# Start-up load order and PE warm-up, first attention stack timing, early Exp table load, and softmax-merge engine split

A Trainium2 kernel in Tile, reviewed for correctness before it was run.

## The reference

~~~python
import math
import jax, jax.numpy as jnp
from jax import lax
import numpy as np
D_MODEL = 1024
BATCH = 1
SEQ = 1024
DEPTH = 1
HEAD_DIM = 64
HEADS_PER_GROUP = 8
DILATED_GROUPS = ((128, 1), (512, 4), (2048, 16))
N_GROUPS = len(DILATED_GROUPS)
N_ATTN_HEADS = N_GROUPS * HEADS_PER_GROUP
ATTN_W = N_ATTN_HEADS * HEAD_DIM
ATTN_OUT_W = HEADS_PER_GROUP * HEAD_DIM
BLOCK = 128
REL_BUCKETS = 32
REL_MAX_DISTANCE = 2048
CONV_CHANNELS = D_MODEL
CONV_WIDTH = 31
FFN_HIDDEN = -(-8 * D_MODEL // (3 * 256)) * 256
IN_W = 3 * ATTN_W + 2 * CONV_CHANNELS + 2 * D_MODEL
RMS_EPS = 1e-6
LN_EPS = 1e-5
NEG_INF = -1e30
kernel_name = "hybrid_dilated_attn_conformer_conv_gated_block"
def rms_norm(x, g):
    xf = x.astype(jnp.float32)
    y = xf * lax.rsqrt(jnp.mean(xf * xf, axis=-1, keepdims=True) + RMS_EPS)
    return (y * g.astype(jnp.float32)).astype(x.dtype)
def layer_norm(x, g, b):
    xf = x.astype(jnp.float32)
    mu = jnp.mean(xf, axis=-1, keepdims=True)
    xc = xf - mu
    y = xc * lax.rsqrt(jnp.mean(xc * xc, axis=-1, keepdims=True) + LN_EPS)
    return (y * g.astype(jnp.float32) + b.astype(jnp.float32)).astype(x.dtype)
def rel_bucket(dist):
    max_exact = REL_BUCKETS // 2
    d = jnp.maximum(dist, 0)
    df = jnp.maximum(d, 1).astype(jnp.float32)
    large = max_exact + (jnp.log(df / max_exact) / math.log(REL_MAX_DISTANCE / max_exact)
                         * (REL_BUCKETS - max_exact)).astype(jnp.int32)
    large = jnp.minimum(large, REL_BUCKETS - 1)
    return jnp.where(d < max_exact, d, large)
def dilated_group_attention(q, k, v, bias_tab, window, dilation):
    B, S, H, Dh = q.shape
    span = window // dilation
    L = S // dilation
    nb = -(-L // BLOCK)
    Lp = nb * BLOCK
    n_prev = -(-span // BLOCK)
    kb_len = (n_prev + 1) * BLOCK
    def to_sub(t, front):
        t = t.reshape(B, L, dilation, H, Dh).transpose(0, 2, 1, 3, 4)
        return jnp.pad(t, ((0, 0), (0, 0), (front, Lp - L), (0, 0), (0, 0)))
    qb = to_sub(q, 0).reshape(B, dilation, nb, BLOCK, H, Dh)
    def band(t):
        tb = to_sub(t, n_prev * BLOCK).reshape(B, dilation, nb + n_prev, BLOCK, H, Dh)
        return jnp.concatenate([tb[:, :, j:j + nb] for j in range(n_prev + 1)], axis=3)
    kb, vb = band(k), band(v)
    a = jnp.arange(BLOCK, dtype=jnp.int32)[:, None]
    c = jnp.arange(kb_len, dtype=jnp.int32)[None, :]
    offset = a - c + n_prev * BLOCK
    bias = bias_tab[rel_bucket(offset * dilation)].astype(jnp.float32).transpose(2, 0, 1)
    kj = (jnp.arange(nb, dtype=jnp.int32)[:, None, None] - n_prev) * BLOCK + c[None]
    valid = (offset >= 0) & (offset <= span) & (kj >= 0)
    s = jnp.einsum('brnqhd,brnkhd->brnhqk', qb, kb).astype(jnp.float32) * (Dh ** -0.5) + bias
    s = jnp.where(valid[:, None], s, NEG_INF)
    lse = jax.nn.logsumexp(s, axis=-1)
    p = jnp.exp(s - lse[..., None])
    o = jnp.einsum('brnhqk,brnkhd->brnqhd', p, vb.astype(jnp.float32))
    o = o.reshape(B, dilation, Lp, H, Dh)[:, :, :L].transpose(0, 2, 1, 3, 4).reshape(B, S, H, Dh)
    lse = lse.transpose(0, 1, 2, 4, 3).reshape(B, dilation, Lp, H)[:, :, :L]
    lse = lse.transpose(0, 2, 1, 3).reshape(B, S, H)
    return o, lse
def dilated_attention_mixer(q, k, v, rel_bias_table, w_attn_out):
    B, S = q.shape[0], q.shape[1]
    outs, lses = [], []
    for g, (window, dilation) in enumerate(DILATED_GROUPS):
        tab = rel_bias_table[:, g * HEADS_PER_GROUP:(g + 1) * HEADS_PER_GROUP]
        o_g, lse_g = dilated_group_attention(q[:, :, g], k[:, :, g], v[:, :, g], tab, window, dilation)
        outs.append(o_g)
        lses.append(lse_g)
    alpha = jax.nn.softmax(jnp.stack(lses, axis=0), axis=0)
    o = jnp.einsum('gbsh,gbshd->bshd', alpha, jnp.stack(outs, axis=0))
    o = o.reshape(B, S, ATTN_OUT_W).astype(w_attn_out.dtype)
    return o @ w_attn_out
def conformer_conv_mixer(glu_in, b_glu, w_dw, b_dw, g_ln, b_ln, w_conv_out, b_conv_out):
    h = glu_in + b_glu
    u, gate = jnp.split(h, 2, axis=-1)
    u = u * jax.nn.sigmoid(gate)
    u = lax.conv_general_dilated(
        u, w_dw.reshape(CONV_WIDTH, 1, CONV_CHANNELS).astype(u.dtype),
        window_strides=(1,), padding=[(CONV_WIDTH - 1, 0)],
        dimension_numbers=('NWC', 'WIO', 'NWC'),
        feature_group_count=CONV_CHANNELS) + b_dw
    u = jax.nn.silu(layer_norm(u, g_ln, b_ln))
    return u @ w_conv_out + b_conv_out
def swiglu_ffn(h, w_ffn_in, w_ffn_out):
    gate, up = jnp.split(h @ w_ffn_in, 2, axis=-1)
    return (jax.nn.silu(gate) * up) @ w_ffn_out
def setup_inputs(seed: int = 0) -> dict:
    key = jax.random.key(seed)
    ks = jax.random.split(key, 20)
    f32 = jnp.float32
    def nrm(k, shape, scale):
        return jax.random.normal(k, shape, f32) * scale
    def gain(k, shape):
        return 1.0 + 0.05 * jax.random.normal(k, shape, f32)
    return {
        "x": jax.random.normal(ks[0], (BATCH, SEQ, D_MODEL), f32),
        "rel_bias_table": nrm(ks[1], (REL_BUCKETS, N_ATTN_HEADS), 0.2),
        "g_pre_mix": gain(ks[2], (DEPTH, D_MODEL)),
        "w_in": nrm(ks[3], (DEPTH, D_MODEL, IN_W), D_MODEL ** -0.5),
        "b_glu": nrm(ks[4], (DEPTH, 2 * CONV_CHANNELS), 0.02),
        "w_dw": nrm(ks[5], (DEPTH, CONV_WIDTH, CONV_CHANNELS), CONV_WIDTH ** -0.5),
        "b_dw": nrm(ks[6], (DEPTH, CONV_CHANNELS), 0.02),
        "g_conv_ln": gain(ks[7], (DEPTH, CONV_CHANNELS)),
        "b_conv_ln": nrm(ks[8], (DEPTH, CONV_CHANNELS), 0.02),
        "w_conv_out": nrm(ks[9], (DEPTH, CONV_CHANNELS, D_MODEL), CONV_CHANNELS ** -0.5),
        "b_conv_out": nrm(ks[10], (DEPTH, D_MODEL), 0.02),
        "w_attn_out": nrm(ks[11], (DEPTH, ATTN_OUT_W, D_MODEL), ATTN_OUT_W ** -0.5),
        "w_mix_out": nrm(ks[12], (DEPTH, D_MODEL, D_MODEL), D_MODEL ** -0.5),
        "g_post_mix": gain(ks[13], (DEPTH, D_MODEL)),
        "g_pre_ffn": gain(ks[14], (DEPTH, D_MODEL)),
        "w_ffn_in": nrm(ks[15], (DEPTH, D_MODEL, 2 * FFN_HIDDEN), D_MODEL ** -0.5),
        "w_ffn_out": nrm(ks[16], (DEPTH, FFN_HIDDEN, D_MODEL), FFN_HIDDEN ** -0.5),
        "g_post_ffn": gain(ks[17], (DEPTH, D_MODEL)),
    }
def reference(x, rel_bias_table, g_pre_mix, w_in, b_glu, w_dw, b_dw, g_conv_ln, b_conv_ln,
              w_conv_out, b_conv_out, w_attn_out, w_mix_out, g_post_mix, g_pre_ffn,
              w_ffn_in, w_ffn_out, g_post_ffn):
    B, S, D = x.shape
    for l in range(DEPTH):
        h = rms_norm(x, g_pre_mix[l])
        z = h @ w_in[l]
        q, k, v, glu_in, z_ga, z_gc = jnp.split(
            z, np.cumsum([ATTN_W, ATTN_W, ATTN_W, 2 * CONV_CHANNELS, D_MODEL]).tolist(), axis=-1)
        shp = (B, S, N_GROUPS, HEADS_PER_GROUP, HEAD_DIM)
        y_attn = dilated_attention_mixer(q.reshape(shp), k.reshape(shp), v.reshape(shp),
                                         rel_bias_table, w_attn_out[l])
        y_conv = conformer_conv_mixer(glu_in, b_glu[l], w_dw[l], b_dw[l], g_conv_ln[l],
                                      b_conv_ln[l], w_conv_out[l], b_conv_out[l])
        merged = jax.nn.sigmoid(z_ga) * y_attn + jax.nn.sigmoid(z_gc) * y_conv
        x = x + rms_norm(merged @ w_mix_out[l], g_post_mix[l])
        h = rms_norm(x, g_pre_ffn[l])
        x = x + rms_norm(swiglu_ffn(h, w_ffn_in[l], w_ffn_out[l]), g_post_ffn[l])
    return x
_drawn_inputs = setup_inputs
def setup_inputs(seed=0):
    import zlib
    import numpy as np
    out = dict(_drawn_inputs(seed))
    spreads = {}
    factors = {'b_glu': 3.046, 'b_conv_ln': 3.637}
    for name, (base, spread) in spreads.items():
        noise = np.random.default_rng([zlib.crc32(name.encode()), seed]).standard_normal(out[name].shape)
        drawn = base * np.exp(spread * noise) if base else spread * noise
        out[name] = __import__('jax').numpy.asarray(drawn.astype(out[name].dtype))
    for name, factor in factors.items():
        out[name] = (out[name] * factor).astype(out[name].dtype)
    return out
~~~

## The kernel before

This version passed the check below.

Parts that the change does not touch are left out, as marked.

~~~python
from contextlib import ExitStack
from collections import deque
import math
import concourse.bass as bass
import concourse.tile as tile
from concourse import mybir
from concourse._compat import with_exitstack
F32 = mybir.dt.float32
F32R = mybir.dt.float32r
AF = mybir.ActivationFunctionType
OP = mybir.AluOpType
AX = mybir.AxisListType
T = 1024
D = 1024
KT = 8
H = 512
FF = 2816
FT = FF // 128
TAPS = 31
DILS = (1, 4, 8)
SPAN = 128
NEG = -1e30
RMS_EPS = 1e-6
ROOT = 1 / 32
LN_EPS = 1e-5
RV, RU = 0.42, 0.8
LD, PC = 2, (18, 20, 26)
FIRST = 4
LATE = 1
EARLY = 1
PLAIN = 2
LAST = 5
NSLOT = 42
NRING = 3
NHALF = 11
C_PRE, C_BU, C_BG, C_DW, C_BDW = 0, 8, 16, 24, 24 + 8 * TAPS
C_GLN = C_BDW + 8
C_BLN, C_BCO, C_POST, C_PREF, C_POSTF = (C_GLN + 8 * (i + 1) for i in range(5))
NPAR = C_POSTF + 8
def f(ap):
    return ap.bitcast(F32)
class Build:
    def __init__(self, ctx, tc, aps):
        self.tc, self.nc = tc, tc.nc
        self.__dict__.update(aps)
        self.small = ctx.enter_context(tc.tile_pool(name="small", bufs=1))
        self.pool = ctx.enter_context(tc.tile_pool(name="big", bufs=1))
        self.pctx = None
        self.dram = ctx.enter_context(tc.tile_pool(name="dr", bufs=1, space=bass.MemoryType.DRAM))
# ... lines 50 to 55 left out
    def slot(self, dt=F32, shape=None):
        self.uid += 1
        return self.pool.tile(shape or [128, 1024], dt, tag="b", bufs=NSLOT, name=f"b{self.uid}")
    def ring(self):
        self.uid += 1
        return self.pool.tile([128, 1024], F32, tag="d", bufs=NRING, name=f"d{self.uid}")
    def half(self, dt=F32):
        self.uid += 1
        return self.pool.tile([128, 512], dt, tag="c", bufs=NHALF, name=f"c{self.uid}")
    def banks(self, **tags):
# ... lines 66 to 69 left out
        self.psum = self.pctx.enter_context(self.tc.tile_pool(
            name=f"ps{self.uid}", bufs=1, space=bass.MemoryType.PSUM, reuse_waits="tile"))
        self.tags = tags
    def bank(self, tag="g"):
        self.uid += 1
        return self.psum.tile([128, 512], F32, tag=tag, bufs=self.tags[tag], name=f"p{self.uid}")
    def tiny(self, n, tag, bufs):
        self.uid += 1
        return self.small.tile([128, n], F32, tag=tag, bufs=bufs, name=f"{tag}{self.uid}")
# ... lines 79 to 82 left out
    ticks, conv_sums = 0, False
    def later(self, n, step):
        self.plan.setdefault(self.ticks + n, []).append(step)
    def tick(self):
# ... lines 87 to 118 left out
    PIECE = 3
# ... lines 120 to 204 left out
    def weights(self, i):
        J = self.jobs
# ... lines 207 to 225 left out
    def pair(self, i):
        J = self.jobs
# ... lines 228 to 267 left out
    def winograd(self, W, T, f11, f12, f21, f22):
        nc = self.nc
        X, Z = self.bank(), self.bank()
# ... lines 271 to 275 left out
        Z = x1 = None
        self.prod(X, W["S2"], T["T2"], False, False)
        nc.scalar.copy(x2, X)
        V = self.bank()
        if rest:
            rest()
        self.prod(V, W["S1"], T["T1"], True, False)
        nc.scalar.copy(v1, V)
        if self.sums:
# ... lines 285 to 289 left out
        v1 = None
        self.prod(V, W["S4"], T["B22"], False, True)
        if rest:
            rest()
        rest = f12(V, x2)
        V = x2 = None
        self.prod(X, W["A22"], T["T4"], False, True)
        if rest:
            rest()
        f21(X)
    def quarter_sums(self, B, blocks):
        nc = self.nc
        T = {n: [] for n in ("T1", "T2", "T3", "T4")}
# ... lines 303 to 306 left out
        for i in range(4):
            b11, b12, b22 = B[0][i], B[1][i], B[1][i + 4]
            t1 = self.half()
            nc.vector.tensor_tensor(t1, b11, b12, op=OP.subtract)
            nc.vector.scalar_tensor_tensor(b11, t1, -1.0, b22, op0=OP.mult, op1=OP.subtract)
# ... lines 312 to 325 left out
    def rstd(self, acc, n, eps_col, gap=3):
        nc = self.nc
        nt = n // 128
        ps = self.bank("s")
        for t in range(nt):
            nc.tensor.matmul(ps[:, t:t + 1], acc[:, t * 128:(t + 1) * 128], self.mean_col,
                             start=True, stop=True)
        st = self.tiny(8, "st", 2)
        rs = self.tiny(8, "rs", 2)
        nc.scalar.activation(st[:, :nt], ps[:, :nt], AF.Sqrt, bias=eps_col)
        nc.vector.reciprocal(rs[:, :nt], st[:, :nt])
        nc.vector.tensor_tensor(st[:, :nt], rs[:, :nt], rs[:, :nt], op=OP.mult)
        nc.vector.scalar_tensor_tensor(st[:, :nt], ps[:, :nt], eps_col, st[:, :nt], op0=OP.add, op1=OP.mult)
        nc.vector.tensor_scalar(st[:, :nt], st[:, :nt], -0.5, 1.5, op0=OP.mult, op1=OP.add)
        nc.vector.tensor_tensor(rs[:, :nt], rs[:, :nt], st[:, :nt], op=OP.mult)
        yield gap
        out = []
        for b in range(0, nt, 4):
            pb = self.bank("s")
            for t in range(b, min(nt, b + 4)):
                nc.tensor.transpose(pb[:, (t - b) * 128:(t - b + 1) * 128],
                                    rs[:, t:t + 1].to_broadcast([128, 128]), self.ident)
            out.append(pb)
        return out
    def consts(self):
        nc = self.nc
        self.ident = self.small.tile([128, 128], F32, name="ident")
        nc.gpsimd.dma_start(self.ident, self.p_ident)
        self.mean_col = self.small.tile([128, 1], F32, name="mean_col")
        nc.vector.memset(self.mean_col, 1.0 / D)
        self.eps_rms = self.small.tile([128, 1], F32, name="eps_rms")
        nc.vector.memset(self.eps_rms, RMS_EPS)
        self.eps_ln = self.small.tile([128, 1], F32, name="eps_ln")
        nc.vector.memset(self.eps_ln, LN_EPS)
        warm = self.tiny(1, "warm", 1)
        nc.scalar.activation(warm, self.eps_ln, AF.Square)
    def col(self, c):
        return self.par[:, c:c + 1]
    def bias_lines(self):
        nc = self.nc
        self.rep = []
        def load(g):
            oh = self.slot()
            nc.sync.dma_start(oh[0:33, :384], self.p_onehot[g])
            return oh
        nxt = load(0)
        tab = self.half()
        nc.gpsimd.memset(tab[32:33, :24], 1.0)
        nc.gpsimd.dma_start(tab[0:32, :24], self.p_tab)
        yield 10
        for g in range(3):
            oh, nxt = nxt, load(g + 1) if g < 2 else None
            ps = self.bank()
            nc.tensor.matmul(ps[0:8, :384], tab[0:33, g * 8:(g + 1) * 8], oh[0:33, :384],
                             start=True, stop=True)
            yield 1
            nc.scalar.copy(oh[64:72, :384], ps[0:8, :384])
            line = self.dram.tile([8, 384], F32, name=f"line{g}")
            nc.sync.dma_start(line, oh[64:72, :384])
            rep = self.dram.tile([8, 128, 384], F32, name=f"rep{g}")
            yield 10
            nc.sync.dma_start(rep, bass.AP(tensor=line.tensor, offset=line.offset,
                                           ap=[[384, 8], [0, 128], [1, 384]]))
            self.rep.append(rep)
            yield 14
    def bias_tile(self, g, hp):
        nc = self.nc
        bt = self.half()
        rep = self.rep[g]
        base = rep.offset + 2 * hp * 128 * 384
        nc.sync.dma_start(bt.rearrange("p (h c) -> p h c", h=2),
                          bass.AP(tensor=rep.tensor, offset=base + 127,
                                  ap=[[383, 128], [128 * 384, 2], [1, 256]]))
        return bt
    def start(self, jobs):
        nc = self.nc
        n = len(jobs)
        xs = [self.slot() for _ in range(KT)]
        for i in jobs:
            self.raw[i] = self.slot()
        self.sent = self.queued = jobs[-1] + 1
        self.gains = self.small.tile([128, 8], F32, name="gains")
        nc.scalar.dma_start(self.gains, self.p_par[:, C_PRE:C_PRE + 8])
        w = [(self.raw[i], self.jobs[i][0]) for i in jobs]
        nc.sync.dma_start(w[0][0][:, :256], w[0][1][:, :256])
        nc.sync.dma_start(xs[0][:, :H], self.xT[0][:, :H])
        nc.scalar.dma_start(xs[0][:, H:], self.xT[0][:, H:])
        self.consts()
        for x, d in w[1:]:
            nc.sync.dma_start(x[:, :256], d[:, :256])
        nc.sync.dma_start(xs[1], self.xT[1])
        for x, d in w:
            nc.sync.dma_start(x[:, 256:], d[:, 256:])
        w = x = None
        for kt in range(2, KT):
            nc.sync.dma_start(xs[kt], self.xT[kt])
        self.par = self.small.tile([128, NPAR], F32, name="par")
        nc.gpsimd.dma_start(self.par, self.p_par)
        banks = [[self.bank() for _ in range(2)] for _ in range(n)]
        W = [(self.slot(F32R), self.slot(F32R)) for _ in range(n)]
        self.hH, self.hL, acc = [], [], None
        def weight_parts(i, kt):
            s = slice(kt * 128, (kt + 2) * 128)
            wh, wl = W[i]
            nc.scalar.copy(wh[:, s], self.raw[jobs[i]][:, s])
            nc.vector.tensor_tensor(wl[:, s], self.raw[jobs[i]][:, s], f(wh[:, s]), op=OP.subtract)
        def square(kt):
            q = self.slot()
            nc.scalar.activation(q, xs[kt], AF.Square)
            if acc is not None:
                nc.vector.tensor_tensor(q, q, acc, op=OP.add)
            return q
        weight_parts(0, 0)
        for kt in range(KT):
            hi, lo = self.slot(F32R), self.slot(F32R)
            for s in (slice(0, H), slice(H, T)) if kt == 0 else (slice(0, T),):
                nc.scalar.activation(hi[:, s], xs[kt][:, s], AF.Copy, scale=self.gains[:, kt:kt + 1])
                nc.vector.scalar_tensor_tensor(lo[:, s], xs[kt][:, s], self.gains[:, kt:kt + 1], f(hi[:, s]),
                                               op0=OP.mult, op1=OP.subtract)
            if kt % 2 == 0:
                for i in range(n):
                    if kt or i:
                        weight_parts(i, kt)
            if kt:
                acc = square(kt - 1)
            self.hH.append(hi)
            self.hL.append(lo)
        acc = square(KT - 1)
        for i in jobs:
            del self.raw[i]
        self.load_ahead(jobs[-1] + 2)
        self.queue_split(jobs[-1] + 2)
        norm = self.rstd(acc, T, self.eps_rms)
        pb = None
        for kt in range(KT):
            s = slice(kt * 128, (kt + 1) * 128)
            for i in range(n):
                for a, b in ((W[i][0], self.hH), (W[i][0], self.hL), (W[i][1], self.hH)):
                    for hf in range(2):
                        nc.tensor.matmul(banks[i][hf], a[:, s], b[kt][:, hf * H:(hf + 1) * H],
                                         start=kt == 0 and a is W[i][0] and b is self.hH,
                                         stop=kt == KT - 1 and a is W[i][1])
                self.tick()
            if kt == KT - 3:
                next(norm)
            if kt == KT - 2:
                try:
                    next(norm)
                except StopIteration as e:
                    pb = e.value
        self.rs = self.slot()
        for hf in range(2):
            nc.scalar.copy(self.rs[:, hf * H:(hf + 1) * H], pb[hf])
        self.xs = xs
        return banks
    def renorm(self):
        nc = self.nc
        nh, nl = [], []
        for kt in range(KT + 1):
            if kt < KT:
                nh.append(self.slot(F32R))
                x = self.xs[kt]
                nc.vector.scalar_tensor_tensor(x, x, self.gains[:, kt:kt + 1], self.rs, op0=OP.mult, op1=OP.mult)
                nc.scalar.copy(nh[kt], x)
                yield 1
            if kt:
                nl.append(self.slot(F32R))
                nc.vector.tensor_tensor(nl[-1], self.xs[kt - 1], f(nh[kt - 1]), op=OP.subtract)
                yield 2
        self.new = nh, nl
# ... lines 496 to 498 left out
    def gate_out(self, j, sg, hf, ps, raw):
        nc = self.nc
        s = sg[:, hf * H:(hf + 1) * H]
        if raw:
            nc.vector.tensor_tensor(s, ps, self.rs[:, hf * H:(hf + 1) * H], op=OP.mult)
            ps = s
        nc.scalar.activation(s, ps, AF.Sigmoid, bias=self.col(C_BG + j))
    def glu_out(self, j, sg, hf, ps, raw):
        nc = self.nc
        s = sg[:, hf * H:(hf + 1) * H]
        if raw:
            t = self.half()
            nc.vector.tensor_tensor(t, ps, self.rs[:, hf * H:(hf + 1) * H], op=OP.mult)
            ps = t
        nc.vector.scalar_tensor_tensor(s, ps, self.col(C_BU + j), s, op0=OP.add, op1=OP.mult)
    def gate(self, j, job, raw=False):
        w = self.weights(job)
        sg = self.slot()
        for hf in range(2):
            self.gate_out(j, sg, hf, self.unit(w, self.h_rhs(hf), KT), raw)
        return sg
    def glu(self, j, job, sg, raw=False):
        w = self.weights(job)
        for hf in range(2):
            self.glu_out(j, sg, hf, self.unit(w, self.h_rhs(hf), KT), raw)
        return sg
    def lag(self, b, i):
        return self.col(C_DW + b * TAPS + i)
    def conv_consts(self):
        nc = self.nc
        self.nbu = self.small.tile([128, 8], F32, name="nbu")
        nc.vector.tensor_scalar(self.nbu, self.par[:, C_BU:C_BU + 8], -1.0, None, op0=OP.mult)
        w = self.par[:, C_DW:C_DW + 8 * TAPS].rearrange("p (b i) -> p b i", b=8)
        self.pairs = self.small.tile([128, 8, 15], F32, name="pairs")
        nc.vector.tensor_tensor(self.pairs, w[:, :, 0:30:2], w[:, :, 1:31:2], op=OP.add)
        self.bias2 = self.small.tile([128, 8], F32, name="bias2")
        nc.vector.tensor_scalar(self.bias2, self.par[:, C_BDW:C_BDW + 8], 2.0, None, op0=OP.mult)
    def conv(self):
        nc = self.nc
# ... lines 538 to 543 left out
        def phases(u):
            x = u.rearrange("p (m e) -> p e m", e=2)
            s = self.half()
            nc.gpsimd.tensor_tensor(s, x[:, 0], x[:, 1], op=OP.add)
            return x[:, 0], x[:, 1], s
        nxt, src = fetch(0), None
        yield 0
        for b in range(8):
# ... lines 552 to 558 left out
            A = [self.bank("cv") for _ in range(3)]
# ... lines 560 to 586 left out
            A = s = None
# ... lines 588 to 604 left out
    HOLD = 5
# ... lines 606 to 655 left out
    def qk_pair(self, g, hp, job):
# ... lines 657 to 700 left out
        self.winograd(self.pair(job), self.T, row1(0), row1(1), f21, f22)
    def stacks(self, g, hp):
        st = self.tiny(96, "stat", 3).rearrange("p (g u e) -> p g u e", g=3, u=8)
        return [g, hp, [[None] * 3, [None] * 3], None, st, 0]
    def stack_load(self, p):
# ... lines 706 to 721 left out
        else:
            p[3] = self.bias_tile(p[0], p[1])
    def double(self, p, hf):
        s, top, low = slice(hf * H, (hf + 1) * H), slice(0, 64), slice(64, 128)
        for k, a, b in p[2]:
            self.nc.gpsimd.tensor_copy(a[low, s], f(a[top, s]))
            self.nc.gpsimd.tensor_copy(b[top, s], f(b[low, s]))
    def other_stats(self, p):
        for i in range(2):
# ... lines 731 to 745 left out
    def value_parts(self, x, i):
        v = self.slot(F32R)
        d = v.rearrange("p (t e c) -> p t e c", t=8, e=2)
        y = x[:, i * H:(i + 1) * H].rearrange("p (t c) -> p t c", t=8)
        self.nc.gpsimd.tensor_copy(d[:, :, 0], y)
        self.nc.gpsimd.tensor_tensor(d[:, :, 1], y, f(d[:, :, 0]), op=OP.subtract)
        return v
    def v(self, g, hg, now, then):
        nc = self.nc
        W = [x for w in self.timed(now, then, 4, 16) for x in w]
        def out(i, x):
# ... lines 757 to 762 left out
            if i == 7:
                self.later(8, lambda: setattr(self, "vn", self.vn + 1))
        for i in range(8):
            ps = self.bank("g" if self.normed > 8 else "gto"[i % 3])
            t = slice(i * 128, (i + 1) * 128)
            for kt in range(KT):
                w = W[kt // 2][:, kt % 2 * H:(kt % 2 + 1) * H]
                a, b = self.hH[kt][:, t], self.hL[kt][:, t]
                nc.tensor.matmul(ps, a, w, start=kt == 0, stop=kt == KT - 1, skip_group_check=True)
                nc.tensor.matmul(ps[:, 256:], b, w[:, :256], start=False, stop=kt == KT - 1, skip_group_check=True)
                if kt % 2:
                    for _ in range(6):
# ... lines 775 to 787 left out
            if g == 0:
                y = y.rearrange("p k t (e c) -> p k e t c", e=2)
                d = x.rearrange("p (e t c) -> p e t c", e=2, t=4)[:, :, i % 4 - 1:i % 4 + 1]
            nc.gpsimd.tensor_tensor(d, y[:, 0], y[:, 1], op=OP.add)
            if i % 4 == 3:
                self.later(5, lambda i=i, x=x: out(i, x))
                x = None
    LT, LP = 4, 5
    added = None
    normed = 0
    def attention(self):
        live, s, total = {}, 0, 96
        order = [(g, 2 * hg + i) for hg in range(2) for g in range(3) for i in range(2)]
        nxt, cur, u, x, V = self.stacks(*order.pop(0)), None, 8, None, None
        for i in range(5):
            self.stack_load(nxt)
        second, doubled = self.stacks(*order.pop(0)), 0
        def there():
            return nxt[1] // 2 * 3 + nxt[0] < self.vn
        while s < total + self.LP:
            if s < total:
                if x is None and nxt and there():
                    x = self.values(*nxt[:2])
                if u == 8:
                    while self.normed < 9 or x is None:
                        if second and second[5] < min(5, self.normed - 6):
                            self.stack_load(second)
                        if cur is None and doubled < min(2, self.normed - 5):
                            self.double(nxt, doubled)
                            doubled += 1
                        if x is None and there():
                            x = self.values(*nxt[:2])
                        yield 0
                    cur, u, nxt, V = nxt, 0, None, []
                    self.ending = s == total - 8
                live[s] = a = {}
                self.att_s(a, cur, V, u)
                u += 1
                if u in (4, 5):
                    if len(V) < 2:
                        V.append(self.value_parts(x, u - 4))
                    if u == 5:
                        x = None
                if u == 6 and cur[0] == 2:
                    self.other_stats(cur)
                if u in (6, 7) and nxt:
                    self.double(nxt, u - 6)
                if u == 8:
                    cur[2] = cur[3] = V = None
                if u == 1:
                    if second:
                        nxt, second = second, None
                    elif order:
                        nxt = self.stacks(*order.pop(0))
                if nxt and nxt[5] < 5:
                    self.stack_load(nxt)
            if 0 <= s - 1 < total:
                self.att_e(live[s - 1])
            yield 0
            done, self.added = self.added, None
            if done:
                next(done)
            if 0 <= s - self.LT < total:
                self.att_t(live, s - self.LT)
# ... lines 852 to 861 left out
    def att_s(self, a, p, V, u):
# ... lines 863 to 871 left out
        q, k = slice(u * 128, (u + 1) * 128), slice(blocks[0] * 128, blocks[0] * 128 + n)
        ps = self.bank("s")
        for hh in range(2):
            y, *x = ops[hh]
            for i in range(2):
                nc.tensor.matmul(ps[:, hh * 256:hh * 256 + n], x[i][:, q], y[:, k], start=i == 0, stop=i == 1)
        sp = self.half()
        for hh in range(2):
            nc.vector.tensor_tensor_reduce(sp[:, hh * 256:hh * 256 + n], ps[:, hh * 256:hh * 256 + n],
                                           bt[:, hh * 256 + 256 - n:(hh + 1) * 256], 1.0, 3e38, OP.add, OP.min,
                                           st[:, g, self.place(g, u), hh:hh + 1])
        a.update(g=g, hp=hp, u=u, blocks=blocks, sp=sp, V=V, p=p, n=n)
    def att_e(self, a):
# ... lines 885 to 887 left out
        for hh in range(2):
            nc.scalar.activation(sp[:, hh * 256:hh * 256 + n], sp[:, hh * 256:hh * 256 + n], AF.Exp, scale=-1.0,
                                 bias=st[:, hh:hh + 1], accum_out=st[:, 2 + hh:3 + hh])
        if u == 7 and g < 2:
# ... lines 892 to 899 left out
    def att_t(self, live, k):
# ... lines 901 to 913 left out
        items = None
        hi, lo = self.half(F32R), self.half(F32R)
        nc.scalar.copy(hi[:, :n], ps[:, :n])
        nc.vector.tensor_tensor(lo[:, :n], ps[:, :n], f(hi[:, :n]), op=OP.subtract)
        a["pt", hh] = hi, lo
    def att_p(self, live, k):
# ... lines 920 to 922 left out
        if hh == 0:
            a["o"] = self.bank("o")
        ps = a["o"]
        hi, lo = a.pop(("pt", hh))
        if g == 2:
            todo = [(u, 0, 128, 0), (u + 1, 128, 128, 128)]
# ... lines 929 to 931 left out
        for e, (z, cols) in enumerate(((hi, 128), (lo, 66))):
            for j, (kb, x, n, q) in enumerate(todo):
# ... lines 934 to 936 left out
                o = ps[0:cols, hh * 256 + q:hh * 256 + q + n]
                nc.tensor.matmul(o, v[:, c:c + cols], z[:, x:x + n], start=e == 0 and j == 0,
                                 stop=e == 1 and j == len(todo) - 1, skip_group_check=True)
                if j == 0:
                    yield 0
# ... lines 942 to 946 left out
    def att_o(self, a, ps):
        nc = self.nc
        low = self.half()
        nc.scalar.copy(low[0:64], ps[64:128])
        yield
# ... lines 952 to 954 left out
        O = self.O
# ... lines 956 to 966 left out
        if u == 6:
            kept = g == 2 and hp > 1
            if not kept:
                self.later(6, lambda x=self.O: nc.sync.dma_start(self.d_att[g, hp], x))
            if g == 2:
                self.merges.append(self.bg(self.merge(hp, a["p"][4], self.O if kept else None)))
            self.O = None
    def spread(self, hp, g):
        x, d = self.slot(), self.d_w[hp]
        for e in range(2):
            self.nc.sync.dma_start(x[e * 64:(e + 1) * 64], bass.AP(
                tensor=d.tensor, offset=d.offset + (2 * g + e) * T, ap=[[0, 64], [1, T]]))
        return x
    def merge(self, hp, st, last):
        nc = self.nc
        yield 2
        t = self.tiny(128, "mrg", 1)
        m, r = (t[:, i * 16:(i + 1) * 16].rearrange("p (u e) -> p u e", u=8) for i in range(2))
        w = t[:, 32:80].rearrange("p (g u e) -> p g u e", g=3, u=8)
        low, tot = st[:, :, :, 0:2], st[:, :, :, 2:4]
        nc.vector.tensor_reduce(m, low.rearrange("p g u e -> p u e g"), AX.X, OP.min)
        nc.vector.tensor_tensor(w, low, m.unsqueeze(1).to_broadcast([128, 3, 8, 2]), op=OP.subtract)
        nc.scalar.activation(t[:, 32:80], t[:, 32:80], AF.Exp, scale=-1.0)
        yield 2
        nc.vector.tensor_tensor(tot, tot, w, op=OP.mult)
        nc.vector.tensor_reduce(m, tot.rearrange("p g u e -> p u e g"), AX.X, OP.add)
        nc.vector.reciprocal(r, m)
        nc.vector.tensor_tensor(t[:, 80:].rearrange("p (g e u) -> p g u e", g=3, e=2).rearrange("p g u e -> p g u e"), w,
                                r.unsqueeze(1).to_broadcast([128, 3, 8, 2]), op=OP.mult)
        yield 1
        m = r = w = low = tot = None
        yield 8 if hp > 2 else 3
        ps = self.bank("t")
        nc.tensor.transpose(ps[0:48, :128], t[:, 80:], self.ident)
        nc.scalar.copy(t[0:48], ps[0:48, :128])
        ps = None
        self.weighed += 1
        yield 1
        (nc.gpsimd if hp > 1 else nc.sync).dma_start(self.d_w[hp].rearrange("f (u p) -> (f u) p", u=8), t[0:48])
        t = None
        yield 4
        while not self.ending or hp > self.turn:
            yield 0
# ... lines 1010 to 1021 left out
        self.turn += hp == 0
        while self.fine is not None or hp > self.done:
            yield 0
        nc.vector.tensor_tensor(y, y, x, op=OP.mult)
# ... lines 1026 to 1029 left out
        w = None
        w = load(2) if last is None else last
        last = None
        yield 1
# ... lines 1034 to 1057 left out
    def conv_norm(self):
        nc = self.nc
        mean = self.slot()
        A = []
# ... lines 1062 to 1067 left out
        for hf in range(2):
            s = slice(hf * H, (hf + 1) * H)
            ps = self.bank("s")
            nc.tensor.matmul(ps, self.mean_col.to_broadcast([128, 128]), self.csum[:, s], start=True, stop=True)
            nc.scalar.copy(mean[:, s], ps)
        self.csum = None
        yield 1
        q = []
        for b in range(10):
# ... lines 1077 to 1083 left out
            if b > 2:
                p = q.pop(0)
                nc.vector.tensor_tensor(q[0], q[0], p, op=OP.add)
            p = None
            yield 3 - b % 2
        mean = None
        yield 3
        pb = yield from self.rstd(q[0], T, self.eps_ln, 6)
        rs = self.slot()
        for hf in range(2):
            nc.scalar.copy(rs[:, hf * H:(hf + 1) * H], pb[hf])
        q = None
        for b in range(9):
            if b < 8:
                nc.vector.tensor_tensor(A[b], A[b], rs, op=OP.mult)
            if b:
                a, A[b - 1] = A[b - 1], None
                nc.scalar.activation(a, a, AF.Silu, bias=self.col(C_BLN + b - 1), scale=self.col(C_GLN + b - 1))
                self.later(4, lambda b=b, a=a: nc.sync.dma_start(self.d_act[b - 1], a))
                a = None
                self.normed = b
            yield 1
        yield 11
        self.normed = 9
    room = False
    def conv_split(self):
        self.cop = [[], []]
        nc = self.nc
        def load():
            x = self.slot()
            for e in range(2):
                hf, b = divmod(self.cn + e, 8)
                nc.sync.dma_start(x[:, e * H:(e + 1) * H], self.d_act[b][:, hf * H:(hf + 1) * H])
            self.cn += 2
            return x
        self.cn = 0
        x = [load(), load()]
        yield 16
        for i in range(16):
# ... lines 1123 to 1125 left out
            if i % 2:
                x.pop(0)
            while self.cn < 16 and len(x) < (3 if self.room else 2):
                x.append(load())
# ... lines 1130 to 1158 left out
    def mix_norm(self, tt, banks, x):
# ... lines 1160 to 1170 left out
        if tt % 4 == 3:
            yield 8
            op, y = [], None
            for kt in range(8):
                ps = self.bank("s")
                for i in range(4):
                    nc.tensor.transpose(ps[:, i * 128:(i + 1) * 128], self.hn[tt // 4][i][:, kt * 128:(kt + 1) * 128], self.ident)
                if y is not None:
                    op.append(self.split(y, H))
                if kt % 2 == 0:
# ... lines 1181 to 1192 left out
def build(ctx, tc, aps):
    B = Build(ctx, tc, aps)
    nc = B.nc
    J = B.jobs
# ... lines 1197 to 1200 left out
    NQ, NK = 0, 12
    NU, NG, NGA, NGC = 24, 32, 40, 48
# ... lines 1203 to 1219 left out
    B.d_conv = [B.dram.tile([128, 1024], F32, name=f"dconv{b}") for b in range(8)]
    B.d_ga = [B.dram.tile([128, 1024], F32, name=f"dga{b}") for b in range(8)]
    B.d_act = [B.dram.tile([128, 1024], F32, name=f"dact{b}") for b in range(8)]
    B.d_u = [B.dram.tile([128, 1024], F32, name=f"du{b}") for b in range(8)]
    B.d_qk = {(g, hp): [B.dram.tile([256, 1024], F32, name=f"d{n}{g}{hp}") for n in "kq"]
              for g in range(3) for hp in range(4)}
    B.d_gc = [B.dram.tile([128, 1024], F32, name=f"dgc{b}") for b in range(8)]
    B.d_x2 = [B.dram.tile([128, 1024], F32, name=f"dx2{t}") for t in range(8)]
    B.d_q = {n: [B.dram.tile([128, H], F32, name=f"dq{n}_{p}") for p in range(FT // 2)]
             for n in ("A11", "A12", "A22", "S1", "S2", "S3", "S4")}
    B.d_att = {(g, hp): B.dram.tile([128, T], F32, name=f"datt{g}{hp}") for g in range(3) for hp in range(4)}
    B.d_v = {(g, hp): B.dram.tile([T, 128] if g else [128, T], F32, name=f"dv{g}{hp}") for g in range(3) for hp in range(4)}
    B.d_w = [B.dram.tile([6, T], F32, name=f"dw{p}") for p in range(4)]
    B.d_st = {(g, hp): B.dram.tile([T, 4], F32, name=f"dst{g}{hp}") for g in range(2) for hp in range(4)}
# ... lines 1234 to 1243 left out
    for hf in range(2):
        B.glu_out(0, sgs[0], hf, banks[1][hf], True)
    u_out(0, sgs[0])
    for hf in range(2):
        B.gate_out(1, sgs[1], hf, banks[2][hf], True)
    banks = None
    B.banks(g=5, cv=3)
    rn = B.bg(B.renorm())
    bl = B.bg(B.bias_lines())
    u_out(1, B.glu(1, glu_jobs[1][1], sgs[1], True))
    sgs = None
    u_out(2, B.glu(2, glu_jobs[2][1], B.gate(2, glu_jobs[2][0], True), True))
    B.finish(rn)
    B.hH, B.hL = B.new
    xs = [[x[:, hf * H:(hf + 1) * H] for x in B.xs] for hf in range(2)]
    B.new = B.xs = B.rs = None
    h = [[(x[:, hf * H:(hf + 1) * H], y[:, hf * H:(hf + 1) * H]) for x, y in zip(B.hH, B.hL)] for hf in range(2)]
    qs = B.bg(B.quarter_sums(xs, (h[0][:4], h[0][4:], h[1][4:])))
    h = xs = None
    B.conv_consts()
    conv = B.conv()
    next(conv)
    for j in range(3, FIRST):
        u_out(j, B.glu(j, glu_jobs[j][1], B.gate(j, glu_jobs[j][0])))
    def plain_gate(n, job, early):
        w = B.weights(job) if early else B.timed([job], co[:1], 3, 9)[0]
        for hf in range(2):
            if hf and n == 7 - EARLY:
                B.later(2, lambda: setattr(B, "room", True))
            ps = B.unit(w, B.h_rhs(hf), KT)
            if early:
                s = B.half()
                nc.scalar.copy(s, ps)
                B.half_out(B.d_gc[n], hf, s)
# ... lines 1278 to 1280 left out
        if not early:
            B.later(4, lambda: nc.sync.dma_start(B.d_gc[n], s))
    for n in range(EARLY):
        plain_gate(8 - EARLY + n, early[n], True)
    B.first_sums(qs)
    def beside():
        B.wsplit = nc.gpsimd
        B.conv_sums = True
        B.bg(conv)
    B.summed = beside
# ... lines 1291 to 1303 left out
    B.PIECE = 4
    for _ in conv:
        pass
    B.gens = [e for e in B.gens if e[0] is not conv]
    B.conv_sums = False
    while B.to_sum:
        B.channel_sum()
    assert bl not in B.gens
    B.banks(g=2, s=2, t=2, o=2)
    B.bank("s")
    B.OT, B.merges = {}, []
    cn = B.bg(B.conv_norm())
    att = B.attention()
    B.vsum = B.slot()
    vs = list(vj.values()) + [late[:1] or co[:1]]
    for i, (g, hg) in enumerate(vj):
        B.v(g, hg, vs[i], vs[i + 1])
        if i == 0:
            next(att)
            B.fine = att
        elif i == 4:
            assert cn not in B.gens
            cs = []
            B.later(16, lambda: cs.append(B.bg(B.conv_split())))
    B.vsum = None
    B.RATE = RU
    B.PIECE = 3
    for n in range(LATE):
        plain_gate(8 - LATE - EARLY + n, late[n], False)
    B.hH = B.hL = None
    def conv_rhs(hf):
        def at(kt):
            while len(B.cop[hf]) <= kt:
                next(cs[0][0])
            x = B.cop[hf][kt]
            return x[:, :H], x[:, H:]
        return at
    mg = {}
    def gate_load(d, late=0):
        c = B.slot()
        if late:
            B.later(late, lambda: nc.sync.dma_start(c, d))
        else:
            nc.sync.dma_start(c, d)
        return c
    nxt = gate_load(B.d_gc[0], 1)
    ws = {}
    for n, hf in [(n, hf) for hf in range(2) for n in range(3)] + [(n, hf) for n in range(3, 8) for hf in range(2)]:
        if hf == 0:
            ws[n] = B.weights(co[n])
            mg[n] = nxt
            nxt = gate_load(B.d_gc[n + 1]) if n < 7 else (gate_load(B.d_ga[0]), gate_load(B.d_gc[0]))
        if B.tags["g"] == 2 and B.weighed == 4:
            B.banks(g=6, s=2)
        ps = B.unit(ws[n], conv_rhs(hf), KT)
        c = mg[n].rearrange("p (m e) -> p e m", e=2)[:, hf]
        if n >= 8 - LATE - EARLY:
            nc.scalar.activation(c, c, AF.Sigmoid)
        nc.vector.scalar_tensor_tensor(c, ps, B.col(C_BCO + n), c, op0=OP.add, op1=OP.mult)
        if hf:
            B.later(9, lambda n=n: nc.sync.dma_start(B.d_gc[n], mg.pop(n)))
            c = None
            del ws[n]
    B.finish(cs[0])
    B.cop = None
    assert B.fine is None
    for e in B.merges:
        B.finish(e)
# ... lines 1372 to 1375 left out
    B.PIECE = 1
    B.wsplit = nc.gpsimd
    for n in range(8):
        B.ahead = int(n >= 5)
        w = B.weights(ao[n])
        (c, y), nxt = nxt, (gate_load(B.d_ga[n + 1]), gate_load(B.d_gc[n + 1])) if n < 7 else None
        for hf in range(2):
            s = slice(hf * H, (hf + 1) * H)
# ... lines 1384 to 1394 left out
    W = [B.weights(mx[0])]
# ... lines 1396 to 1481 left out
    for j in range(0, PLAIN, 2):
        def plain_sums(n, p=j // 2, q=[held.pop((j + e, hf)) for e in range(2) for hf in range(2)]):
            if n == 0:
                sums(p, q[0], None, q[1], None)
# ... lines 1486 to 1493 left out
    NP = FT // 2
    ORDER = (("A11", "B11"), ("A12", "B21"), ("S2", "T2"), ("S1", "T1"), ("S4", "B22"), ("S3", "T3"), ("A22", "T4"))
    wo = aps["w_fo"]
    Wo, al, ws, T2, T3 = {}, {}, {}, {}, {}
    L, R = slice(0, H), slice(H, T)
# ... lines 1499 to 1544 left out
    LEAD, AHEAD = 5, 3
# ... lines 1546 to 1589 left out
    C = [[B.slot() for _ in range(4)], []]
    SS = [[B.tiny(4, "so", 8) for _ in range(4)] for _ in range(2)]
# ... lines 1592 to 1638 left out
    X, Y = [B.bank("x") for _ in range(4)], None
    for i in range(7):
        if i == 1 or i == 3:
            Y = [B.bank("y") for _ in range(4)]
# ... lines 1643 to 1698 left out
def kernel(**inputs):
# ... lines 1700 to 1703 left out
    A = np.ascontiguousarray
# ... lines 1705 to 1745 left out
    aps = {n: nc.dram_tensor(n, a.shape, mybir.dt.from_np(a.dtype), kind="ExternalInput").ap()
           for n, a in arrays.items()}
    aps["out"] = nc.dram_tensor("out", (1024, 1024), F32, kind="ExternalOutput").ap()
# ... lines 1749 to 1753 left out
~~~

## The change

The change shortens the kernel's start. The first `xs[0]` half and `gains` head the load queues, `ident` and `par` move behind the activations, and idle bf16 products on zeros warm the tensor engine while data arrives. The first attention stack is loaded during the first `v` pass and doubled at fixed ticks instead of being polled against `normed`. An `Exp` on one column pulls the activation table in before attention needs it. The small merge steps are spread over ticks, with two multiplies moved from the vector engine to GpSimd.

~~~diff
--- before.py
+++ after.py
@@ -349,9 +349,8 @@
         return out
     def consts(self):
         nc = self.nc
         self.ident = self.small.tile([128, 128], F32, name="ident")
-        nc.gpsimd.dma_start(self.ident, self.p_ident)
         self.mean_col = self.small.tile([128, 1], F32, name="mean_col")
         nc.vector.memset(self.mean_col, 1.0 / D)
         self.eps_rms = self.small.tile([128, 1], F32, name="eps_rms")
         nc.vector.memset(self.eps_rms, RMS_EPS)
@@ -396,21 +395,30 @@
         nc.sync.dma_start(bt.rearrange("p (h c) -> p h c", h=2),
                           bass.AP(tensor=rep.tensor, offset=base + 127,
                                   ap=[[383, 128], [128 * 384, 2], [1, 256]]))
         return bt
+    def idle_products(self):
+        nc = self.nc
+        z = self.half()
+        nc.vector.memset(z[:, :256], 0.0)
+        z = z[:, :256].bitcast(mybir.dt.bfloat16)
+        ps = self.bank("s")
+        for _ in range(9):
+            nc.tensor.matmul(ps, z[:, :128], z, start=True, stop=True)
     def start(self, jobs):
         nc = self.nc
         n = len(jobs)
         xs = [self.slot() for _ in range(KT)]
         for i in jobs:
             self.raw[i] = self.slot()
         self.sent = self.queued = jobs[-1] + 1
         self.gains = self.small.tile([128, 8], F32, name="gains")
-        nc.scalar.dma_start(self.gains, self.p_par[:, C_PRE:C_PRE + 8])
+        nc.sync.dma_start(self.gains, self.p_par[:, C_PRE:C_PRE + 8])
         w = [(self.raw[i], self.jobs[i][0]) for i in jobs]
+        nc.scalar.dma_start(xs[0][:, :H], self.xT[0][:, :H])
         nc.sync.dma_start(w[0][0][:, :256], w[0][1][:, :256])
-        nc.sync.dma_start(xs[0][:, :H], self.xT[0][:, :H])
-        nc.scalar.dma_start(xs[0][:, H:], self.xT[0][:, H:])
+        self.idle_products()
+        nc.sync.dma_start(xs[0][:, H:], self.xT[0][:, H:])
         self.consts()
         for x, d in w[1:]:
             nc.sync.dma_start(x[:, :256], d[:, :256])
         nc.sync.dma_start(xs[1], self.xT[1])
@@ -418,10 +426,11 @@
             nc.sync.dma_start(x[:, 256:], d[:, 256:])
         w = x = None
         for kt in range(2, KT):
             nc.sync.dma_start(xs[kt], self.xT[kt])
+        nc.sync.dma_start(self.ident, self.p_ident)
         self.par = self.small.tile([128, NPAR], F32, name="par")
-        nc.gpsimd.dma_start(self.par, self.p_par)
+        nc.sync.dma_start(self.par, self.p_par)
         banks = [[self.bank() for _ in range(2)] for _ in range(n)]
         W = [(self.slot(F32R), self.slot(F32R)) for _ in range(n)]
         self.hH, self.hL, acc = [], [], None
         def weight_parts(i, kt):
@@ -434,15 +443,16 @@
             nc.scalar.activation(q, xs[kt], AF.Square)
             if acc is not None:
                 nc.vector.tensor_tensor(q, q, acc, op=OP.add)
             return q
-        weight_parts(0, 0)
         for kt in range(KT):
             hi, lo = self.slot(F32R), self.slot(F32R)
             for s in (slice(0, H), slice(H, T)) if kt == 0 else (slice(0, T),):
                 nc.scalar.activation(hi[:, s], xs[kt][:, s], AF.Copy, scale=self.gains[:, kt:kt + 1])
                 nc.vector.scalar_tensor_tensor(lo[:, s], xs[kt][:, s], self.gains[:, kt:kt + 1], f(hi[:, s]),
                                                op0=OP.mult, op1=OP.subtract)
+                if kt == 0 and s.start == 0:
+                    weight_parts(0, 0)
             if kt % 2 == 0:
                 for i in range(n):
                     if kt or i:
                         weight_parts(i, kt)
@@ -464,11 +474,11 @@
                     for hf in range(2):
                         nc.tensor.matmul(banks[i][hf], a[:, s], b[kt][:, hf * H:(hf + 1) * H],
                                          start=kt == 0 and a is W[i][0] and b is self.hH,
                                          stop=kt == KT - 1 and a is W[i][1])
+                if kt == KT - 2 and i == 0:
+                    next(norm)
                 self.tick()
-            if kt == KT - 3:
-                next(norm)
             if kt == KT - 2:
                 try:
                     next(norm)
                 except StopIteration as e:
@@ -800,9 +810,11 @@
         order = [(g, 2 * hg + i) for hg in range(2) for g in range(3) for i in range(2)]
         nxt, cur, u, x, V = self.stacks(*order.pop(0)), None, 8, None, None
         for i in range(5):
             self.stack_load(nxt)
-        second, doubled = self.stacks(*order.pop(0)), 0
+        for hf in range(2):
+            self.later(22 + 5 * hf, lambda p=nxt, hf=hf: self.double(p, hf))
+        second = self.stacks(*order.pop(0))
         def there():
             return nxt[1] // 2 * 3 + nxt[0] < self.vn
         while s < total + self.LP:
             if s < total:
@@ -811,11 +823,8 @@
                 if u == 8:
                     while self.normed < 9 or x is None:
                         if second and second[5] < min(5, self.normed - 6):
                             self.stack_load(second)
-                        if cur is None and doubled < min(2, self.normed - 5):
-                            self.double(nxt, doubled)
-                            doubled += 1
                         if x is None and there():
                             x = self.values(*nxt[:2])
                         yield 0
                     cur, u, nxt, V = nxt, 0, None, []
@@ -984,15 +993,19 @@
         m, r = (t[:, i * 16:(i + 1) * 16].rearrange("p (u e) -> p u e", u=8) for i in range(2))
         w = t[:, 32:80].rearrange("p (g u e) -> p g u e", g=3, u=8)
         low, tot = st[:, :, :, 0:2], st[:, :, :, 2:4]
         nc.vector.tensor_reduce(m, low.rearrange("p g u e -> p u e g"), AX.X, OP.min)
+        yield 1
         nc.vector.tensor_tensor(w, low, m.unsqueeze(1).to_broadcast([128, 3, 8, 2]), op=OP.subtract)
         nc.scalar.activation(t[:, 32:80], t[:, 32:80], AF.Exp, scale=-1.0)
         yield 2
-        nc.vector.tensor_tensor(tot, tot, w, op=OP.mult)
+        nc.gpsimd.tensor_tensor(tot, tot, w, op=OP.mult)
+        yield 1
         nc.vector.tensor_reduce(m, tot.rearrange("p g u e -> p u e g"), AX.X, OP.add)
+        yield 1
         nc.vector.reciprocal(r, m)
-        nc.vector.tensor_tensor(t[:, 80:].rearrange("p (g e u) -> p g u e", g=3, e=2).rearrange("p g u e -> p g u e"), w,
+        yield 1
+        nc.gpsimd.tensor_tensor(t[:, 80:].rearrange("p (g e u) -> p g u e", g=3, e=2).rearrange("p g u e -> p g u e"), w,
                                 r.unsqueeze(1).to_broadcast([128, 3, 8, 2]), op=OP.mult)
         yield 1
         m = r = w = low = tot = None
         yield 8 if hp > 2 else 3
@@ -1102,8 +1115,10 @@
                 self.later(4, lambda b=b, a=a: nc.sync.dma_start(self.d_act[b - 1], a))
                 a = None
                 self.normed = b
             yield 1
+        nc.scalar.activation(rs[:, :1], self.eps_ln, AF.Exp)
+        rs = None
         yield 11
         self.normed = 9
     room = False
     def conv_split(self):
@@ -1315,12 +1330,12 @@
     cn = B.bg(B.conv_norm())
     att = B.attention()
     B.vsum = B.slot()
     vs = list(vj.values()) + [late[:1] or co[:1]]
+    B.later(20, lambda: next(att))
     for i, (g, hg) in enumerate(vj):
         B.v(g, hg, vs[i], vs[i + 1])
         if i == 0:
-            next(att)
             B.fine = att
         elif i == 4:
             assert cn not in B.gens
             cs = []
~~~

## The check

The check is the build for the chip, then a run in the instruction-level simulator with its race detector on. The run must end, and the outputs must be finite and agree with the reference within bounds. The ways it can end:

A. it passes
B. a data race: two accesses to the same memory (SBUF, PSUM or DRAM) that nothing orders, a PSUM bank conflict among them
C. a semaphore race: a wait that different increments can meet, or an increment or clear that is not ordered with a wait and can change what the wait sees
D. deadlock or hang: instructions wait on each other for ever, whether the build finds the cycle, the simulator stops, or the run times out
E. NaN or inf turns up in an output or on the way
F. wrong values: finite, but they differ from the reference by more than the check allows
G. a read of memory that was never written or still holds another tile's data, or an access out of bounds
H. the build refuses the kernel: no space, an operand or instruction that the hardware rules do not allow, or a check of the builder such as low-precision accumulation
I. the chip stops the program with an error

## The review, before the run

**First attention stack (least trusted).** `B.later(20, lambda: next(att))` issues five `stack_load` calls inside the first `v` pass instead of after it. Each of the two heads holds `[k, a, b]`, so about six tag "b" slots are taken some 12 ticks earlier.

A rough count near tick 20:
- `hH` and `hL`: 16
- current weights: 4
- next weights, raw and split: about 4
- the eight `A` tiles, `mean` and the `q` tiles: about 12
- `vsum`: 1

That is about 37, or 43 with the stack, against `NSLOT = 42`. Some lines are hidden, so the number is uncertain.

An overshoot is a stall unless every live tile waits on a later first write. Several tiles can leave without a new slot. The `q` chain folds to one by in-place adds, the finished `x` goes out by DMA, and `mean` goes once the last subtract is done. From the end of that pass the stack demand equals the old one. A deadlock is possible but not the likely outcome.

**Doubling before use.** The copies are planned at 22 and 27 ticks after the first step, so at ticks 42 and 47. `att_s` needs `self.normed < 9` to be false. The visible yields of `conv_norm` give at least 1 + 25 + 3 + 6 + 9 + 11 = 55 ticks from about the same origin, so both copies are traced before the first score product. `p=nxt` binds the list, and all five loads run before the first yield, so `p[2]` is complete. `p[2]` is cleared only at `u == 8`, much later. The name `doubled` is removed along with its visible uses.

**Generator stepping.** `B.fine = att` is set after the first pass, which has about 32 ticks if one tick follows each odd `kt`. The tick-20 step therefore comes first. An extra step would only repeat the polling loop.

**Merge.** `mrg` has one buffer. The yields on the path from start to the `d_w` DMA grow from 9 to 13 in sum for `hp` 2. If `RATE` is steps per tick: Merge 3 may start about 8 / 0.8 = 10 ticks later and first writes its `t` at about tick 12, so it can be traced before merge 2's DMA. The new write then waits for the release. That DMA depends only on merge 2's copy, so there is no cycle.

The GpSimd operands `tot`, `w` and `t[:, 80:]` are all SBUF fp32 with three free dimensions. No PSUM operand reaches GpSimd, which the Trainium skill, "PSUM — Partial Sum Buffer", forbids. Each multiply stays within its own partitions. Cross-engine order comes from tile tracking.

`weighed == 4` comes a few ticks later, well within the 16 units of the following loop. If it came too late, the bank switch would be delayed, not made early.

**Idle products.** `z[:, :256]` in fp32 is 1024 bytes, exactly 512 bf16 columns, and all of it is memset. Nine `start=True, stop=True` products fill one 512-column fp32 bank. The "s" tag already exists, because `rstd` uses it here. This bank is never read, and its release depends only on the nine products, so `rstd` can cycle through the tag as before. The width-changing `bitcast` is a small build risk.

**Loads.** `ident` is allocated in `consts` and written by the later sync DMA, before the first transpose is traced. `par` is written before any `col` use. No cast appears: `gains` already came from `p_par` on a hardware queue, and `ident` is F32. `p_ident`'s dtype is hidden but almost surely fp32; the Trainium skill, "DMA: Bandwidth & Descriptors", reserves casts for the GpSimd path. The two `xs[0]` halves are disjoint.

**Start loop.** `weight_parts(0, 0)` runs once, since `s.start == 0` holds only for the first half at `kt == 0`, and the later loop skips it by `if kt or i`. `rstd` yields once. The first `next(norm)` is at `kt == 6, i == 0`, and the second follows the same `kt`, so `pb` is set before the copies to `self.rs`.

**Exp preload.** It overwrites `rs[:, :1]` after the last `A[b]` multiply. The write-after-read is tracked, nothing reads it afterwards, and exp(1e-5) is finite.

**Numerics.** All multiplies keep their operands and fp32 type.

Chances: A 0.80, B 0.02, C 0.01, D 0.08, E 0.01, F 0.02, G 0.02, H 0.03, I 0.01.

Forecast: A

## The result

The version deadlocked.

~~~text
DeadlockException: Deadlock detected!
Tile mrg1220_7396 (needed by I-7397, InstTensorReduce from kernel.py::996) is waiting for a slot of tag 'mrg' of pool 'small' (bufs=1); all of that tag's slots are held by mrg1152_7088.
If the tiles on a line above must be live at the same time, raise bufs= for their tag or give some of them another tag.
  line 1764, in kernel: with tile.TileContext(nc) as tc:
~~~

## The repair

A later version passed the same check. Against the failing version:

~~~diff
--- before.py
+++ after.py
@@ -983,19 +983,19 @@
     def spread(self, hp, g):
         x, d = self.slot(), self.d_w[hp]
         for e in range(2):
             self.nc.sync.dma_start(x[e * 64:(e + 1) * 64], bass.AP(
                 tensor=d.tensor, offset=d.offset + (2 * g + e) * T, ap=[[0, 64], [1, T]]))
         return x
     def merge(self, hp, st, last):
         nc = self.nc
         yield 2
-        t = self.tiny(128, "mrg", 1)
+        t = self.tiny(128, "mrg", 2)
         m, r = (t[:, i * 16:(i + 1) * 16].rearrange("p (u e) -> p u e", u=8) for i in range(2))
         w = t[:, 32:80].rearrange("p (g u e) -> p g u e", g=3, u=8)
         low, tot = st[:, :, :, 0:2], st[:, :, :, 2:4]
         nc.vector.tensor_reduce(m, low.rearrange("p g u e -> p u e g"), AX.X, OP.min)
         yield 1
         nc.vector.tensor_tensor(w, low, m.unsqueeze(1).to_broadcast([128, 3, 8, 2]), op=OP.subtract)
         nc.scalar.activation(t[:, 32:80], t[:, 32:80], AF.Exp, scale=-1.0)
         yield 2
         nc.gpsimd.tensor_tensor(tot, tot, w, op=OP.mult)
~~~

## Why

**The fault.** `merge` takes its scratch tile with `t = self.tiny(128, "mrg", 1)`, so tag `mrg` has one slot. The change adds four `yield 1` lines between the first write of `t` and its last use. Two merges can then have their `mrg` tiles live at once in code order.

**The arithmetic.** The tile starts at the `OP.min` reduction, which is line 996 of the changed file. It ends at the DMA that writes `self.d_w[hp]` from `t[0:48]`, followed by `t = None`. This counts a `yield n` of a background step as n ticks; the scheduler of those steps is left out.
- Before the change, for `hp` up to 2: 2 + 1 + 3 + 1 = 7 ticks.
- After the change: 1 + 2 + 1 + 1 + 1 + 1 + 3 + 1 = 11 ticks.

A merge starts at `if u == 6` when `g == 2`. `order` puts the two heads of a group next to each other, so merges 0 and 1, and merges 2 and 3, start 8 attention steps apart. Both begin with `yield 2`, so their first writes are equally far apart. If `RATE` is steps per tick, `RU = 0.8` gives 10 ticks and `RV = 0.42` about 19. Ten ticks is longer than 7 and shorter than 11. The message does not name the pair.

**The tool message in code order.** The holder `mrg1152_7088` is created and written first. The waiter `mrg1220_7396` comes next, with I-7397, the line-996 reduction, as its first write. By the count above, at least the holder's DMA and `t = None` come after that, and possibly its transpose and copy too. So the waiter needs the slot that the holder keeps, and the holder's release lies behind the waiter in the code.

**What closes the cycle.** A late release alone need not deadlock. Something the holder still needed must also have been stuck, directly or through other instructions, behind the waiter. The message shows only the slot wait. One candidate is the holder's transpose, which takes `ps = self.bank("t")`, a tag limited to two banks. Another is the DMA's place in its issuing queue among work that waits on Vector results. Neither is shown.

**The repair.** Its only line is `t = self.tiny(128, "mrg", 2)`. The second merge gets its own slot, so I-7397 no longer waits for the first merge's release. This is a cure, because the two tiles really are live together and each now has its own storage. Two slots suffice by the same count: merges 1 and 2 are 40 steps apart, about 50 ticks even at `RU`, so no third tile joins. The price is 128 fp32 columns, 512 bytes per partition.

The rest of the change remains in the passing version: the load order, the idle products, the moved doubling, the `Exp` preload, the GpSimd multiplies and the added yields. Together with the second slot they pass the check; none of them was run alone. Dropping the four yields and keeping one slot would return the span to 7 ticks, but that is not run.

**Not settled.** The evidence does not give the exact tick gap in this build, the pair of merges, or the other links of the cycle.

## On a chip

No harm reaches a chip in this form, because the builder raises `DeadlockException` while it assigns slots and no program comes out. This rests on the tool message; nothing shown tells how such an order would behave if it were forced through.

## The review in hindsight

The review found the right place and computed the overlap: "Merge 3 may start about 8 / 0.8 = 10 ticks later and first writes its `t` at about tick 12, so it can be traced before merge 2's DMA." Its sum of 9 to 13 for the yields was also correct, as it includes the leading `yield 2`.

The step that went wrong is the next one: "That DMA depends only on merge 2's copy, so there is no cycle." It followed one data edge and assumed that the holder's remaining work could always run ahead of the waiter. The copy depends on a transpose that needs a bank of tag `t`, shared in the visible code with a limit of two. The DMA also goes through a queue with other work. None of that was traced.

The visible lines were enough to raise the alarm. The tag has one buffer, the old span of 7 ticks fitted inside the estimated gap of 10, and the new span of 11 does not. That is a lifetime pattern the passing version did not have by the same estimate. The review gave D only 0.08 and put its least trust in tag "b" and `NSLOT`, which the repair left alone.

## What to carry to other kernels

When a change adds yields or delays inside a background step, measure again the span from first write to last use of each tile the step holds, and compare it with the distance to the next instance of that step. If the span exceeds the distance, a one-buffer tag is in doubt, and a buffer for each overlapping instance removes that slot wait. Do not clear a one-buffer overlap by following only the holder's last data edge: its remaining banks and queues must also be free of anything behind the waiter.
